# A change to a kernel

A Trainium2 kernel in Tile. Each change is traced through the code before it is run; then its result is given, and at the end why.

## The reference

~~~python
import jax, jax.numpy as jnp
from jax import lax
import numpy as np
D_MODEL = 1024
BATCH = 1
SEQ = 512
DEPTH = 2
CHUNK = 64
N_MIXERS = 2
HEAD_SIZE = 64
N_HEADS = D_MODEL // HEAD_SIZE
D_FF = 4 * D_MODEL
CONV_WIDTH = 3
D_DECAY_LORA = 64
D_AAA_LORA = 64
D_MV_LORA = 32
D_GATE_LORA = 160
N_CONV_LAYERS = (DEPTH + 1) // 2
N_RWKV_LAYERS = DEPTH // 2
N_VRES = max(N_RWKV_LAYERS - 1, 0)
N_MOD = 6
NORM_EPS = 1e-6
GN_EPS = 64e-5
kernel_name = "hybrid_shortconv_rwkv7_adaln_encoder"
def _rmsnorm(x, g):
    x32 = x.astype(jnp.float32)
    y = x32 * lax.rsqrt(jnp.mean(x32 * x32, axis=-1, keepdims=True) + NORM_EPS)
    return (y * g.astype(jnp.float32)).astype(x.dtype)
def _modulate(h, shift, scale):
    return h * (1 + scale[:, None, :]) + shift[:, None, :]
def _short_conv_mixer(h, w_in, conv_w, w_out):
    bch = h @ w_in
    b_gate, c_gate, hv = jnp.split(bch, 3, axis=-1)
    u = c_gate * hv
    conv = lax.conv_general_dilated(
        u, conv_w[:, None, :], window_strides=(1,),
        padding=[(CONV_WIDTH - 1, 0)],
        dimension_numbers=('NWC', 'WIO', 'NWC'),
        feature_group_count=D_MODEL)
    return (b_gate * conv) @ w_out
def _wkv7_scan(r, w, k, v, a, b):
    bsz, seq = r.shape[0], r.shape[1]
    def to_chunks(t):
        return t.transpose(1, 0, 2, 3).reshape(seq // CHUNK, CHUNK, bsz, N_HEADS, HEAD_SIZE)
    def frame_step(state, inp):
        r_t, w_t, k_t, v_t, a_t, b_t = inp
        sa = jnp.einsum('bhvk,bhk->bhv', state, a_t)
        state = (state * w_t[:, :, None, :]
                 + sa[..., None] * b_t[:, :, None, :]
                 + v_t[..., None] * k_t[:, :, None, :])
        y_t = jnp.einsum('bhvk,bhk->bhv', state, r_t)
        return state, y_t
    def chunk_step(state, inp_chunk):
        return lax.scan(frame_step, state, inp_chunk)
    s0 = jnp.zeros((bsz, N_HEADS, HEAD_SIZE, HEAD_SIZE), jnp.float32)
    inputs = (to_chunks(r), to_chunks(w), to_chunks(k), to_chunks(v), to_chunks(a), to_chunks(b))
    _, y = lax.scan(chunk_step, s0, inputs)
    return y.reshape(seq, bsz, N_HEADS, HEAD_SIZE).transpose(1, 0, 2, 3)
def _rwkv7_mixer(h, v_first, vres, mu, w_rkv, w_o, w0, w1, w2, a0, a1, a2,
                 g1, g2, k_k, k_a, r_k, ln_w, ln_b):
    bsz, seq, d = h.shape
    h_prev = jnp.pad(h, ((0, 0), (1, 0), (0, 0)))[:, :-1]
    xx = h_prev - h
    xr, xw, xk, xv, xa, xg = h[None] + xx[None] * mu[:, None, None, :]
    r, k, v = jnp.einsum('nbsd,nde->nbse', jnp.stack([xr, xk, xv]), w_rkv)
    w = -jax.nn.softplus(-(w0 + jnp.tanh(xw @ w1) @ w2)) - 0.5
    a = jax.nn.sigmoid(a0 + (xa @ a1) @ a2)
    g = jax.nn.sigmoid(xg @ g1) @ g2
    if vres is None:
        v_first = v
    else:
        v0, v1, v2 = vres
        v = v + (v_first - v) * jax.nn.sigmoid(v0 + (xv @ v1) @ v2)
    def heads(t):
        return t.reshape(bsz, seq, N_HEADS, HEAD_SIZE).astype(jnp.float32)
    kk = heads(k * k_k)
    kk = kk / jnp.maximum(jnp.sqrt(jnp.sum(kk * kk, axis=-1, keepdims=True)), 1e-12)
    k = k * (1 + (a - 1) * k_a)
    rh, kh, vh, ah = heads(r), heads(k), heads(v), heads(a)
    decay = jnp.exp(-jnp.exp(heads(w)))
    y = _wkv7_scan(rh, decay, kh, vh, -kk, kk * ah)
    mean = jnp.mean(y, axis=-1, keepdims=True)
    var = jnp.mean(jnp.square(y - mean), axis=-1, keepdims=True)
    y = (y - mean) * lax.rsqrt(var + GN_EPS)
    y = y * ln_w.reshape(N_HEADS, HEAD_SIZE) + ln_b.reshape(N_HEADS, HEAD_SIZE)
    bonus = jnp.sum(rh * kh * r_k, axis=-1, keepdims=True) * vh
    out = ((y + bonus).reshape(bsz, seq, d).astype(h.dtype) * g) @ w_o
    return out, v_first
def setup_inputs(seed: int = 0) -> dict:
    key = jax.random.key(seed)
    ks = iter(jax.random.split(key, 40))
    D = D_MODEL
    nrm = lambda shape, s: jax.random.normal(next(ks), shape, jnp.float32) * s
    uni = lambda shape, lo, hi: jax.random.uniform(next(ks), shape, jnp.float32, lo, hi)
    NC, NR, NV = N_CONV_LAYERS, N_RWKV_LAYERS, N_VRES
    return {
        "x": nrm((BATCH, SEQ, D), 1.0),
        "c": nrm((BATCH, D), 1.0),
        "norm_g": 1.0 + nrm((DEPTH, 2, D), 0.05),
        "final_g": 1.0 + nrm((D,), 0.05),
        "ada_w": nrm((DEPTH, D, N_MOD * D), 0.5 * D ** -0.5),
        "ada_b": nrm((DEPTH, N_MOD * D), 0.02),
        "conv_w_in": nrm((NC, D, 3 * D), D ** -0.5),
        "conv_w": nrm((NC, CONV_WIDTH, D), CONV_WIDTH ** -0.5),
        "conv_w_out": nrm((NC, D, D), D ** -0.5),
        "rw_mu": uni((NR, 6, D), 0.0, 1.0),
        "rw_w_rkv": nrm((NR, 3, D, D), D ** -0.5),
        "rw_w_o": nrm((NR, D, D), D ** -0.5),
        "rw_w0": uni((NR, D), -6.5, -1.5),
        "rw_w1": nrm((NR, D, D_DECAY_LORA), D ** -0.5),
        "rw_w2": nrm((NR, D_DECAY_LORA, D), 0.1 * D_DECAY_LORA ** -0.5),
        "rw_a0": nrm((NR, D), 0.1),
        "rw_a1": nrm((NR, D, D_AAA_LORA), D ** -0.5),
        "rw_a2": nrm((NR, D_AAA_LORA, D), 0.1 * D_AAA_LORA ** -0.5),
        "rw_g1": nrm((NR, D, D_GATE_LORA), D ** -0.5),
        "rw_g2": nrm((NR, D_GATE_LORA, D), D_GATE_LORA ** -0.5),
        "rw_k_k": 0.85 + nrm((NR, D), 0.05),
        "rw_k_a": 1.0 + nrm((NR, D), 0.05),
        "rw_r_k": nrm((NR, N_HEADS, HEAD_SIZE), 0.1),
        "rw_ln_w": 1.0 + nrm((NR, D), 0.05),
        "rw_ln_b": nrm((NR, D), 0.02),
        "rw_v0": 1.0 + nrm((NV, D), 0.1),
        "rw_v1": nrm((NV, D, D_MV_LORA), D ** -0.5),
        "rw_v2": nrm((NV, D_MV_LORA, D), 0.1 * D_MV_LORA ** -0.5),
        "mlp_w1": nrm((DEPTH, D, D_FF), D ** -0.5),
        "mlp_w2": nrm((DEPTH, D_FF, D), D_FF ** -0.5),
    }
def reference(x, c, norm_g, final_g, ada_w, ada_b, conv_w_in, conv_w, conv_w_out,
              rw_mu, rw_w_rkv, rw_w_o, rw_w0, rw_w1, rw_w2, rw_a0, rw_a1, rw_a2,
              rw_g1, rw_g2, rw_k_k, rw_k_a, rw_r_k, rw_ln_w, rw_ln_b,
              rw_v0, rw_v1, rw_v2, mlp_w1, mlp_w2):
    c_act = jax.nn.silu(c)
    v_first = None
    for i in range(DEPTH):
        mod = c_act @ ada_w[i] + ada_b[i]
        sh1, sc1, gt1, sh2, sc2, gt2 = jnp.split(mod, N_MOD, axis=-1)
        h = _modulate(_rmsnorm(x, norm_g[i, 0]), sh1, sc1)
        j = i // N_MIXERS
        if i % N_MIXERS == 0:
            y = _short_conv_mixer(h, conv_w_in[j], conv_w[j], conv_w_out[j])
        else:
            vres = None if v_first is None else (rw_v0[j - 1], rw_v1[j - 1], rw_v2[j - 1])
            y, v_first = _rwkv7_mixer(
                h, v_first, vres, rw_mu[j], rw_w_rkv[j], rw_w_o[j], rw_w0[j], rw_w1[j],
                rw_w2[j], rw_a0[j], rw_a1[j], rw_a2[j], rw_g1[j], rw_g2[j], rw_k_k[j],
                rw_k_a[j], rw_r_k[j], rw_ln_w[j], rw_ln_b[j])
        x = x + gt1[:, None, :] * y
        h = _modulate(_rmsnorm(x, norm_g[i, 1]), sh2, sc2)
        x = x + gt2[:, None, :] * (jnp.square(jax.nn.relu(h @ mlp_w1[i])) @ mlp_w2[i])
    return _rmsnorm(x, final_g)
_drawn_inputs = setup_inputs
def setup_inputs(seed=0):
    import zlib
    import numpy as np
    out = dict(_drawn_inputs(seed))
    spreads = {}
    factors = {'rw_w1': 8.0,
     'rw_w2': 8.0,
     'rw_a0': 8.0,
     'rw_a1': 8.0,
     'rw_a2': 8.0,
     'rw_k_k': 3.521,
     'rw_k_a': 3.091,
     'rw_ln_w': 8.0,
     'rw_ln_b': 29.266}
    for name, (base, spread) in spreads.items():
        noise = np.random.default_rng([zlib.crc32(name.encode()), seed]).standard_normal(out[name].shape)
        drawn = base * np.exp(spread * noise) if base else spread * noise
        out[name] = __import__('jax').numpy.asarray(drawn.astype(out[name].dtype))
    for name, factor in factors.items():
        out[name] = (out[name] * factor).astype(out[name].dtype)
    return out
~~~

## The kernel

This version passes the check below. Parts that the changes do not touch are left out, as marked.

~~~python
import math
from contextlib import ExitStack
import concourse.bass as bass
import concourse.tile as tile
from concourse import mybir
from concourse.masks import make_identity
from concourse._compat import with_exitstack
F32 = mybir.dt.float32
F32R = mybir.dt.float32r
AF = mybir.ActivationFunctionType
ALU = mybir.AluOpType
PSUM = bass.MemoryType.PSUM
DRAM = bass.MemoryType.DRAM
P = 128
D = 1024
T = 512
KB = D // P
NFF = 4
C0 = math.exp(-0.5)
NBIG, NTMP, NRAW, NCV = 36, 8, 2, 3
# ... lines 21 to 26 stand in the diff
    ["ng00", "ng01", "ng10", "ng11", "fg"]
    + [f"ab{l}{v}" for l in range(2) for v in range(6)]
    + ["cw0", "cw1", "cw2"] + [f"mu{i}" for i in range(6)]
    + ["w0", "a0", "kk", "ka", "rk", "lnw", "lnb"])}
NVEC = len(VEC)
@with_exitstack
def trunk(ctx: ExitStack, tc: tile.TileContext, x_in, vec_in, c_in, ada0, ada, cin_a, wmain,
          l1_in, g1_in, l2_in, g2_in, out, stop=None):
    nc = tc.nc
    V, A, G, PE = nc.vector, nc.scalar, nc.gpsimd, nc.tensor
    const = ctx.enter_context(tc.tile_pool(name="const", bufs=1))
    ps = ctx.enter_context(tc.tile_pool(name="ps", bufs=8, space=PSUM))
    dram = ctx.enter_context(tc.tile_pool(name="dram", bufs=1, space=DRAM))
# ... lines 40 to 44 left out
    def bank(shape=(P, T)):
        return ps.tile(list(shape), F32, tag="ps", name=f"ps{uid()}")
    def sm(shape, bufs=2):
        return const.tile(list(shape), F32, tag="s" + "_".join(map(str, shape)), name=f"sm{uid()}", bufs=bufs)
    def big(shape=(P, 2, T), dt=F32R):
        return pool.tile(list(shape), dt, tag="b", name=f"b{uid()}", bufs=NBIG)
    def wtile(shape):
        return pool.tile(list(shape), F32R, tag="w", name=f"w{uid()}", bufs=2 * NCV)
    def tmp(dt=F32):
        return pool.tile([P, T], dt, tag="t", name=f"t{uid()}", bufs=NTMP)
    def pair():
        t = big()
        return t[:, 0], t[:, 1]
    def blocks():
        t = [big(dt=F32) for _ in range(KB // 2)]
        return [t[k // 2][:, k % 2] for k in range(KB)]
    x = blocks()
    vec = const.tile([P, NVEC * KB], F32, name="vec")
    cb = big((P, D), F32)
    junk = big((P, D), F32)
    cr, cs = (big((P, D), F32)[0:1] for _ in range(2))
# ... lines 66 to 69 left out
    def vv(n, k=None):
        o = VEC[n] * KB
        return vec[:, o:o + KB] if k is None else vec[:, o + k:o + k + 1]
    ident = const.tile([P, P], F32, name="ident")
# ... lines 74 to 86 left out
    wst = dict(raw={}, cv={}, nraw=0, ncv=0, pos=0, behind=None)
    NW = wmain.shape[0]
    def split(dst_hi, dst_lo, src, eng=None):
        A.copy(dst_hi, src)
        return (eng or V).tensor_tensor(dst_lo, src, dst_hi.bitcast(F32), op=ALU.subtract)
# ... lines 92 to 102 left out
    def w_conv(upto, spare=False):
        while wst["ncv"] < min(upto, NW):
            i = wst["ncv"]
            w_raw(i + 1)
            hi, lo = ((big if spare else wtile)((P, KB, P)) for _ in range(2))
            wst["last"] = split(hi, lo, wst["raw"].pop(i), G if spare else None)
            wst["cv"][i] = (hi, lo)
            wst["ncv"] += 1
    def w_take(n):
        i = wst["pos"]
        wst["pos"] += n
        w_conv(i + n)
        return [wst["cv"].pop(i + q) for q in range(n)]
    def w_ahead():
        w_conv(wst["pos"] + NCV - 1)
        w_raw(wst["pos"] + NCV - 1 + NRAW - 1)
    FULL = slice(0, T)
    HALVES = [slice(0, T // 2), slice(T // 2, T)]
    def passes(dst, whi, wlo, ahi, alo, start, stop):
        PE.matmul(dst, whi, ahi, start=start, stop=False)
        PE.matmul(dst, whi, alo, start=False, stop=False)
        return PE.matmul(dst, wlo, ahi, start=False, stop=stop)
    def linear(n, acts, norm=None):
        ws = w_take(n)
        pt = [bank() for _ in range(n)]
        for sl in HALVES if norm else (FULL,):
            for k in range(KB):
                if norm and sl.start:
                    norm.block(k, sl)
                hi, lo = acts[k]
                for i in range(n):
                    passes(pt[i][:, sl], ws[i][0][:, k, :], ws[i][1][:, k, :], hi[:, sl], lo[:, sl],
                           k == 0, k == KB - 1)
                if norm and sl.start == 0 and k == KCHAIN:
                    norm.chain(HALVES[1])
        w_ahead()
        return pt
# ... lines 140 to 145 left out
        for _ in range(n):
# ... lines 147 to 168 left out
    def rstd_bcast(acc, sl):
        n = (sl.stop - sl.start) // P
        pt = bank((P, n))
# ... lines 172 to 180 left out
        pb = bank((P, n * P))
        PE.matmul(pb, ones, dg[:, :n, :], start=True, stop=True)
        return pb
    def h_block(k, sl, pb, g, sh, hi, lo=None):
# ... lines 185 to 190 left out
    class Norm:
        def __init__(self, l, s, acc, split_h=True):
            self.l, self.s, self.acc, self.split_h, self.h, self.pb = l, s, acc, split_h, None, {}
        def chain(self, sl):
            l, s = self.l, self.s
            if self.h is None:
                self.g = const.tile([P, KB], F32, name=f"gs{l}{s}")
                V.scalar_tensor_tensor(self.g, mods[l, 3 * s + 1], 1.0, vv(f"ng{l}{s}"), op0=ALU.add, op1=ALU.mult)
                self.h = [pair() for _ in range(KB)] if self.split_h else blocks()
            self.pb[sl.start] = rstd_bcast(self.acc, sl)
# ... lines 201 to 208 left out
    class FinalNorm:
        def __init__(self, acc):
            self.acc = acc
        def chain(self, sl):
            self.pb = rstd_bcast(self.acc, sl)
# ... lines 214 to 238 left out
        pt = [bank() for _ in range(n)]
# ... lines 240 to 274 left out
    def keep_warm(n, after=None):
        for _ in range(n):
# ... lines 277 to 293 left out
    with tc.manual_schedule(engines={mybir.EngineType.PE, mybir.EngineType.DVE, mybir.EngineType.Activation}):
        A.activation(cs, cr, AF.Sigmoid)
        V.tensor_tensor(cs, cr, cs, op=ALU.mult)
# ... lines 297 to 313 left out
        A.activation(sd, pm, AF.Sqrt, scale=1.0 / D, bias=epsn)
        V.reciprocal(sd, sd)
        pb = bank()
# ... lines 317 to 325 left out
        for k in range(KB):
# ... lines 327 to 331 left out
            whi, wlo = w
# ... lines 333 to 347 left out
    for j in range(KB):
        pc, pv, pg = [pts[3 * j + i] if 3 * j + i < NPRE else linear(1, h)[0] for i in range(3)]
# ... lines 350 to 352 left out
        V.tensor_tensor(u, cs, pv, op=ALU.mult)
        t = tmp()
        A.activation(t, u, AF.Identity, scale=vv("cw2", j))
        V.scalar_tensor_tensor(t[:, 1:], u[:, :T - 1], vv("cw1", j), t[:, 1:], op0=ALU.mult, op1=ALU.add)
        V.scalar_tensor_tensor(t[:, 2:], u[:, :T - 2], vv("cw0", j), t[:, 2:], op0=ALU.mult, op1=ALU.add)
        V.tensor_tensor(t, t, pg, op=ALU.mult)
# ... lines 359 to 366 left out
    blk = const.tile([P, P], F32, name="blk")
# ... lines 368 to 375 left out
        G.affine_select(out=mk[:, i], in_=mk[:, i], pattern=[[1, P]], compare_op=op, fill=0.0, base=0,
                        channel_multiplier=-1)
# ... lines 378 to 386 left out
    def mix(n, k, sl, hi=None, lo=None, eng=None, split_now=True, eng_u=None):
        w = sl.stop - sl.start
        o = int(sl.start == 0)
        t = tmp()
        if eng_u is not None:
            eng_u.tensor_scalar(t[:, :w], h[k][:, sl], omu[:, n, k:k + 1], None, op0=ALU.mult)
        else:
            A.activation(t[:, :w], h[k][:, sl], AF.Identity, scale=omu[:, n, k:k + 1])
        def rest():
            V.scalar_tensor_tensor(t[:, o:w], h[k][:, sl.start + o - 1:sl.stop - 1], vv(f"mu{n}", k), t[:, o:w],
                                   op0=ALU.mult, op1=ALU.add)
            if hi is None:
                return t
            split(hi[:, sl], lo[:, sl], t[:, :w], eng)
        return rest() if split_now else rest
    class Mixed(Norm):
# ... lines 403 to 405 left out
        def start(self, k, sl):
            if not self.xk:
                h[:] = self.h
                self.xk.extend(pair() for _ in range(KB))
            super().start(k, sl)
            return mix(2, k, sl, *self.xk[k], eng=G, split_now=False, eng_u=(V, None)[k % 2])
# ... lines 412 to 415 left out
    NCH = T // 64
    xs = dram.tile([P, KB, T], F32, name="xs")
    for k in range(KB):
        nc.sync.dma_start(xs[:, k], x[k])
    def load(*srcs):
        t = big(dt=F32).rearrange("p a b -> p (a b)")
        for r0, src in srcs:
            nc.sync.dma_start(t[r0:r0 + src.shape[0], :src.shape[1]], src)
        return t
    def narrow(src, reps):
        t = big((P, KB, P), F32)
        n = src.shape[1] // KB
# ... lines 428 to 442 stand in the diff
                PE.matmul(kkps[:, b, j, :], sq[:, b * P:(b + 1) * P], blk[:, 0:P:64], start=True, stop=True)
        late.append(norms)
    def flush(n):
# ... lines 446 to 452 stand in the diff
            n, k = steps[mixed_n[0]]
# ... lines 454 to 533 stand in the diff
            PE.matmul(pw, w2h[:, ms], wa, start=True, stop=False)
# ... lines 535 to 568 stand in the diff
            V.tensor_tensor(bt, bt, ei, op=ALU.mult)
            V.scalar_tensor_tensor(bt, al, -1.0, bt, op0=ALU.mult, op1=ALU.mult)
            al3 = al.rearrange("p (c t) -> p c t", t=64)
            V.tensor_tensor(al3[:, :, 1:], al3[:, :, 1:], e3[:, :, :63], op=ALU.mult)
            G.tensor_tensor(m, m, ei, op=ALU.mult)
            V.tensor_tensor(kt, kt, m, op=ALU.mult)
        def chunk_matrix(j):
            al, bt = ar[j][:, 0], kb[j][:, 1]
            pab = bank((P, NCH, 64))
            for c in range(NCH):
                for hh in range(2):
                    hr, cs = slice(64 * hh, 64 * hh + 64), slice(64 * c, 64 * c + 64)
                    PE.matmul(pab[hr, c], bt[hr, cs], al[hr, cs], start=True, stop=True)
# ... lines 582 to 600 stand in the diff
            X = big((P, 32, 32), F32)
            nc.sync.dma_start(X, sc1[:, 32 * q:32 * q + 32, 32 * q:32 * q + 32])
            Xs.append(X)
        s1u = sc1.rearrange("(g u r) s t -> s r g u t", r=2, g=4)
        s2u = sc2.rearrange("q (g u r) s t -> q s r g u t", r=2, g=4)
        for g in range(4):
            for par in range(2):
                o = 64 * par
                G.memset(TT[g][o + 32:o + 64, :, 0:32], 0.0)
                nc.sync.dma_start(TT[g][o:o + 32, :, 32:], s1u[0:32, par, g, :, 32:])
        tms = [tmp() for _ in range(3)]
        def substitute(t, after):
            for eng, q, c0, c1, tm in ((V, 0, 0, 32, tms[0]), (V, 1, 0, 24, tms[1]), (G, 1, 24, 32, tms[2])):
                X, c0 = Xs[q], max(c0, t + 1)
                if c0 < c1:
                    w = c1 - c0
                    tv = tm[:, :t * w].rearrange("p (s c) -> p s c", c=w)
                    m = eng.tensor_tensor(tv, X[:, :t, t:t + 1].broadcast_to([P, t, w]),
                                          X[:, t:t + 1, c0:c1].broadcast_to([P, t, w]), op=ALU.mult)
                    if after is not None and eng is V:
                        behind(m, after)
                    eng.tensor_tensor(X[:, :t, c0:c1], X[:, :t, c0:c1], tv, op=ALU.add)
        def inverted():
            for q in range(2):
                X = Xs[q]
                G.memset(X.rearrange("p s t -> p (s t)")[:, 0:1024:33], 1.0)
# ... lines 627 to 631 left out
        def rows_of(hh, other=False):
            o = 64 * (hh ^ other)
            return slice(o, o + 64)
        cuts = [slice(64 * c, 64 * c + 64) for c in range(NCH)]
        He, Arb, BK, SV, pY = {}, {}, {}, {}, {}
        ob = [None] * KB
        gate = [rm]
        def held(ins):
            behind(ins, gate[0])
        def begin(g):
            for hh in range(2):
                BK[g, hh] = big((P, 2, NCH, 64), F32)
                SV[g, hh] = big((P, 2, NCH, 64), F32)
                held(G.memset(SV[g, hh][rows_of(hh), :, 0], 0.0))
            Arb[g] = big((P, 2, NCH, 64), F32)
            if g:
                even(g)
        def even(g):
# ... lines 650 to 673 stand in the diff
            pw = bank((P, 16, 32))
            for u in range(16):
                for o in (0, 64):
                    PE.matmul(pw[o + 32:o + 64, u], TT[g][o:o + 32, u, 32:], T1[o:o + 32, u], start=True, stop=True)
            W1 = tmp().rearrange("p (u t) -> p u t", t=32)
            for o in (0, 64):
                A.copy(W1[o + 32:o + 64], pw[o + 32:o + 64])
            yield 1.0
            pt = bank((P, 16, 32))
            for u in range(16):
                for o in (0, 64):
                    PE.matmul(pt[o:o + 32, u], W1[o + 32:o + 64, u], TT[g][o + 32:o + 64, u, 32:], start=True, stop=True)
            for o in (0, 64):
                A.copy(TT[g][o:o + 32, :, 32:], pt[o:o + 32])
            yield 1.0
        def turned(j, n, src):
            g, p = j // 2, j % 2
            pt = bank((P, 4, P))
            for b in range(4):
                if n < 2:
                    PE.transpose(out=pt[:, b], in_=src[:, b * P:(b + 1) * P], identity=ident)
                else:
                    PE.matmul(pt[:, b], src[:, b * P:(b + 1) * P], cen, start=True, stop=True)
            st = tmp().rearrange("p (b f) -> p b f", f=P)
            A.copy(st, pt)
            for hh in range(2):
                dst = (BK if n < 2 else SV)[g, hh][rows_of(hh, n > 0), p].rearrange("p (b r) f -> p b r f", r=2)
                for par in range(2):
                    held(nc.sync.dma_start(dst[:, :, par], st[rows_of(par), :, 64 * hh:64 * hh + 64]))
        def rotated(j, n, src):
            g, p = j // 2, j % 2
            st = tmp()
            V.transpose(st, src)
            st = st.rearrange("p (c r f) -> p c r f", r=2, f=32)
            for hh in range(2):
                o = rows_of(hh, n > 0).start
                for r in range(2):
                    for a in range(2):
# ... lines 712 to 727 stand in the diff
                        r = rows_of(hh)
                        PE.matmul(prb[r, c], bt[r, cuts[c]], H[hh][r, 1, cuts[c]], start=True, stop=True)
                    if c % 4 == 3:
                        yield 0.85
                held(V.tensor_tensor(Arb[g][:, p], prb, mask[:, 1].unsqueeze(1).broadcast_to([P, NCH, 64]),
                                     op=ALU.mult))
                for q in range(2):
                    pk = bank((P, 4, 2, 64))
                    for c in range(4):
                        for hh in range(2):
                            r = rows_of(hh)
                            cs = cuts[4 * q + c]
                            PE.matmul(pk[rows_of(hh, True), c], kt[r, cs], H[hh][r, :, cs], start=True, stop=True)
                        if c % 2:
                            yield 0.67
                    for hh in range(2):
                        o = rows_of(hh, True)
                        dst = H[hh][o].rearrange("p n (c t) -> p n c t", t=64)[:, :, 4 * q:4 * q + 4]
                        V.tensor_tensor(dst, pk[o].rearrange("p c n t -> p n c t"),
                                        mask[o].unsqueeze(2).broadcast_to([64, 2, 4, 64]), op=ALU.mult)
                kbv = kb[j].rearrange("p n (c t) -> p n c t", t=64)
                (V if g else G).tensor_tensor(kbv, kbv, eend[g][:, p].unsqueeze(1).unsqueeze(3).broadcast_to([P, 2, NCH, 64]),
                                op=ALU.mult)
            for p in range(2):
                j = 2 * g + p
# ... lines 753 to 764 stand in the diff
            if c == 0:
                for p in range(2):
                    pY[js[p]] = bank()
            pt = bank((P, 4, 2, 64))
            for p in range(2):
                for hh in range(2):
                    PE.matmul(pt[rows_of(hh), 0, p], H(p, hh)[:, 0, cuts[c]], SV[g, hh][:, p, c], start=True, stop=True)
            W = pool.tile([P, 2, 64], F32, tag="wc", name=f"wc{uid()}", bufs=2)
            wc = V.tensor_copy(W, pt[:, 0])
            if c == 0:
                gate[0] = wc
            UV = pool.tile([P, 2, 2, 64], F32, tag="uv", name=f"uv{uid()}", bufs=3)
            for hh in range(2):
                o = rows_of(hh, True)
                behind(A.copy(UV[o, hh], SV[g, hh][o, :, c]), wc)
                if 0 < c < NCH - 1:
                    r = rows_of(hh)
                    G.tensor_tensor(SV[g, hh][r, :, c + 1], SV[g, hh][r, :, c],
                                    eend[g][r, :, c:c + 1].broadcast_to([64, 2, 64]), op=ALU.mult)
# ... lines 784 to 786 left out
            for p in range(2):
                for hh in range(2):
                    r = rows_of(hh)
                    PE.matmul(pt[r, 1, p], TT[g][r, 8 * p + c], W[r, p], start=True, stop=True)
            V.tensor_copy(UV[0:64, 0], pt[0:64, 1])
            A.copy(UV[64:, 1], pt[64:, 1])
            fill(budget[1])
            if c < NCH - 1:
                for p in range(2):
                    for hh in range(2):
                        PE.matmul(pt[rows_of(hh), 2, p], BK[g, hh][:, p, c], UV[:, hh, p], start=True, stop=True)
# ... lines 798 to 809 left out
        def post(g):
# ... lines 811 to 818 left out
            for p in range(2):
                for b in range(4):
                    PE.matmul(pv[:, b, p], sqs[p][:, b * P:(b + 1) * P], blk[:, 0:P:64], start=True, stop=True)
            sd = const.tile([P, 4, 2, 2], F32, name=f"sd{g}")
            A.activation(sd, pv, AF.Sqrt, bias=epsg)
            V.reciprocal(sd, sd)
            for p in range(2):
                A.copy(sqs[p].rearrange("p (b h m) -> p b h m", b=4, h=2),
                       sd[:, :, p].unsqueeze(3).broadcast_to([P, 4, 2, 64]))
            yield 2.0
            yield 1.5
            for p in range(2):
                j = 2 * g + p
                pb = bank()
                for b in range(4):
                    PE.transpose(out=pb[:, b * P:(b + 1) * P], in_=sqs[p][:, b * P:(b + 1) * P], identity=ident)
                yw = sqs[p]
                A.activation(yw, pY[j], AF.Identity, scale=vv("lnw", j))
                V.tensor_tensor(yw, yw, pb, op=ALU.mult)
                V.scalar_tensor_tensor(yw, yw, vv("lnb", j), vt[j], op0=ALU.add, op1=ALU.add)
                V.tensor_tensor(yw, yw, gts[p], op=ALU.mult)
                ob[j] = pair()
                split(*ob[j], yw)
                yield 0.6
        def o_part(g, nxt=None):
            ws = w_take(2)
            gt = mods[1, 2]
            def mm(pt, m, sl):
                for i in range(2):
                    hi, lo = ob[2 * g + i]
                    passes(pt[:, sl], ws[i][0][:, m], ws[i][1][:, m], hi[:, sl], lo[:, sl], i == 0, i == 1)
            fin = nxt is not None
            for m in range(KB - NLAST * fin):
                pt = bank()
                mm(pt, m, FULL)
                residual(pt, m, FULL, gt)
                if fin:
                    add_sq(nxt.acc, m, FULL)
                yield 1.3
            if fin:
                last_tiles(lambda pt, i, sl: mm(pt, KB - NLAST + i, sl), gt, nxt)
            else:
                w_conv(wst["pos"] + 2)
# ... lines 862 to 867 stand in the diff
                left[0] += budget
                while left[0] > 0:
                    c = next(gn, None)
                    if c is None:
                        return
                    left[0] -= c
# ... lines 874 to 902 stand in the diff
            fill(1e9)
        filler([post(NG - 1), o_part(NG - 2)])(1e9)
    n11 = Norm(1, 1, new_acc())
    filler([o_part(NG - 1, n11)])(1e9)
    if stop == "rwkv":
        return dump()
    fin = mlp(1, n11, lambda acc: FinalNorm(acc))
    fin.chain(HALVES[1])
# ... lines 911 to 915 left out
def _layout(inp):
# ... lines 917 to 919 left out
    d["x"] = f("x")[0].T.reshape(KB, P, T).transpose(1, 0, 2).reshape(P, KB * T)
    d["c"] = f("c")
    vs = {"ng00": f("norm_g")[0, 0], "ng01": f("norm_g")[0, 1], "ng10": f("norm_g")[1, 0],
          "ng11": f("norm_g")[1, 1], "fg": f("final_g"),
          "w0": f("rw_w0")[0], "a0": f("rw_a0")[0], "kk": f("rw_k_k")[0], "ka": f("rw_k_a")[0],
          "rk": f("rw_r_k")[0].reshape(-1), "lnw": f("rw_ln_w")[0], "lnb": f("rw_ln_b")[0]}
    for l in range(2):
        for v in range(6):
            vs[f"ab{l}{v}"] = f("ada_b")[l, v * D:(v + 1) * D]
# ... lines 929 to 932 left out
    d["vec"] = np.concatenate([vs[n].reshape(KB, P).T for n in VEC], axis=1)
    aw = f("ada_w").transpose(0, 2, 1).reshape(2, 6, KB, P, D)
    d["ada0"] = aw[0, 0:2].transpose(1, 0, 2, 3)
    d["ada"] = np.concatenate([aw[0, 2:].reshape(4 * KB, P, D), aw[1].reshape(6 * KB, P, D)])
    def cols(w):
        m = w.shape[1] // P
        return w.reshape(KB, P, m, P).transpose(2, 1, 0, 3).reshape(m, P, KB * P)
    ci = cols(f("conv_w_in")[0])
# ... lines 941 to 943 left out
    tiles = order[NPRE:]
    tiles += list(cols(f("conv_w_out")[0]))
    def mlp(l):
        up = cols(f("mlp_w1")[l])
        r = []
        for q in range(NFF):
            r += list(up[q * KB:(q + 1) * KB])
            r += list(cols(f("mlp_w2")[l, q * D:(q + 1) * D]))
# ... lines 952 to 958 stand in the diff
    d["l1"] = np.concatenate([f(n)[0].reshape(KB, P, 64).transpose(1, 0, 2).reshape(P, KB * 64) for n in ("rw_w1", "rw_a1")], 1)
    g1v = f("rw_g1")[0].reshape(KB, P, 160).transpose(1, 0, 2)
    d["g1"] = np.concatenate([g1v[:, :, :P].reshape(P, KB * P), g1v[:, :, P:].reshape(P, KB * 32)], 1)
    d["l2"] = np.concatenate([f("rw_w2")[0], f("rw_a2")[0]], 0)
    d["g2"] = f("rw_g2")[0]
    return {k: np.ascontiguousarray(d[k]) for k in _INS}
def kernel(**inputs):
    import numpy as _np
    import concourse.bacc as _bacc
    from concourse.bass_utils import run_bass_kernel_spmd as _run
    nc = _bacc.Bacc("TRN2", target_bir_lowering=False, num_devices=1)
    arrays, args = {}, []
    for n, a in _layout(inputs).items():
        arrays[f"in_{n}"] = a
        args.append(nc.dram_tensor(f"in_{n}", a.shape, mybir.dt.from_np(a.dtype), kind="ExternalInput").ap())
    args.append(nc.dram_tensor("out_0", (P, KB * T), F32, kind="ExternalOutput").ap())
# ... lines 975 to 978 left out
    return _np.ascontiguousarray(o.reshape(P, KB, T).transpose(2, 1, 0).reshape(1, T, D))
~~~

## The check

Each version is built for the chip and then run in the instruction-level simulator with its race detector on. The run must end, and the outputs must be finite and agree with the reference within bounds. A version can fail by a data race, a semaphore race, a deadlock, NaN or inf, wrong values, a read of memory that it has not written, or a refusal by the build. The simulator fills memory that was never written with NaN and refuses most reads of bytes that still belong to an earlier tile. Tile gives a tile its slot at its first write; tiles of one tag take their slots in the order in which the code first writes them, while other ready work may be reordered; a deadlock over slots is found when the kernel is built.

## Change 1, to the kernel above

~~~diff
--- before.py
+++ after.py
@@ -21,6 +21,7 @@
 NPRE, NLAST, NFIRST, KCHAIN = 7, 3, 3, 2
 NAHEAD, JINV, NWARM = 3, 1, 3
 MANUAL = {mybir.EngineType.PE}
+NKEY, RORDER = 5, (4, 5, 6, 7, 0, 1, 2, 3)
 NORM_EPS = 1e-6
 GN_EPS = 64e-5
 VEC = {n: i for i, n in enumerate(
@@ -428,15 +429,17 @@
         for r in range(reps):
             nc.sync.dma_start(t[:, :, r * n:(r + 1) * n], src.rearrange("p (k m) -> p k m", m=n))
         return t
-    kb = []
+    kb, ar = {}, {}
     kkps = bank((P, 4, KB, 2))
-    last = [None]
-    late = []
+    rn = const.tile([P, 4, KB, 2], F32, name="rn")
+    late, nkey = [], [0]
     def key(pt):
-        j = len(kb)
-        kb.append(big(dt=F32))
+        j = nkey[0]
+        nkey[0] += 1
+        if j not in kb:
+            kb[j] = big(dt=F32)
         A.copy(kb[j][:, 0], pt)
-        sq = kb[j][:, 1]
+        sq = ar[j][:, 0] if j in ar else kb[j][:, 1]
         A.activation(sq, pt, AF.Square, scale=vv("kk", j))
         def norms():
             for b in range(4):
@@ -446,7 +449,13 @@
         while late and n:
             late.pop(0)()
             n -= 1
-    steps = [(n, k) for n in (5, 1, 4) for k in range(KB)]
+    def inv_norms(j0, j1):
+        flush(KB)
+        r = rn[:, :, j0:j1]
+        A.activation(r, kkps[:, :, j0:j1], AF.Sqrt)
+        V.tensor_scalar(r, r, 1e-12, None, op0=ALU.max)
+        V.reciprocal(r, r)
+    steps = [(n, k) for n in (1, 4, 5) for k in range(KB)]
     mixed, mixed_n = {}, [0]
     def mix_ahead(upto):
         while mixed_n[0] < min(upto, len(steps)):
@@ -454,80 +463,47 @@
             mixed[n, k] = mix(n, k, FULL)
             mixed_n[0] += 1
     def lora_step(n, k, outs):
-        mix_ahead(steps.index((n, k)) + 1 + NAHEAD)
+        i = steps.index((n, k))
+        mix_ahead(min(i + 1 + NAHEAD, KB * (i // KB + 1 + (n == 1))))
         t = mixed.pop((n, k))
         for pt, w in outs:
             PE.matmul(pt, w[:, k], t, start=k == 0, stop=k == KB - 1)
     def key_tile():
-        mix_ahead(mixed_n[0] + 1)
         key(linear(1, n10.xk)[0])
-    wl = {5: [narrow(g1_in[:, :D], 1), narrow(g1_in[:, D:], 4)],
-          1: [narrow(l1_in[:, :KB * 64], 2)], 4: [narrow(l1_in[:, KB * 64:], 2)]}
+    wl = {1: [narrow(l1_in[:, :KB * 64], 2)], 4: [narrow(l1_in[:, KB * 64:], 2)]}
     pts = linear(NFIRST, n10.xk, n10)
-    g2r, g3r = load((0, g2_in[0:P])), load(*((32 * r, g2_in[P:160]) for r in range(3)))
     w2r, a2r = (load((0, l2_in[64 * i:64 * i + 64]), (64, l2_in[64 * i:64 * i + 64])) for i in range(2))
     mix_ahead(NAHEAD)
     for pt in pts:
         key(pt)
     gs = dram.tile([P, KB, T], F32, name="gs")
+    sp = dram.tile([KB // 2, 2, P, 2 * T], F32, name="sp")
     with tc.manual_schedule(engines=MANUAL):
-        outs = [(bank(), w) for w in wl[5]]
-        for k in range(KB):
-            if k % 4 == 0:
-                key_tile()
-            lora_step(5, k, outs)
-        (pga, _), (pgb, _) = outs
-        gahl, gb3 = pair(), tmp(F32R)
-        gt_ = tmp()
-        A.activation(gt_, pga, AF.Sigmoid)
-        split(*gahl, gt_)
-        gt_ = tmp()
-        A.activation(gt_[0:96], pgb[0:96], AF.Sigmoid)
-        A.copy(gb3[0:96], gt_[0:96])
-        V.tensor_tensor(gb3[32:64], gt_[32:64], gb3[32:64].bitcast(F32), op=ALU.subtract)
-        g2h, g2l, g3 = big((P, D)), big((P, D)), big((P, D))
-        split(g2h, g2l, g2r)
-        A.copy(g3[0:96], g3r[0:96])
-        V.tensor_tensor(g3[64:96], g3r[64:96], g3[64:96].bitcast(F32), op=ALU.subtract)
         w2h, a2h, l2l = big((P, D)), big((P, D)), big((P, D))
         A.copy(w2h, w2r)
         A.copy(a2h, a2r)
         V.tensor_tensor(l2l[0:64], w2r[0:64], w2h[0:64].bitcast(F32), op=ALU.subtract)
         V.tensor_tensor(l2l[64:], a2r[64:], a2h[64:].bitcast(F32), op=ALU.subtract)
-        lora, xr = {}, []
+        lora = {}
+        wahl = big()
+        wa, aa = wahl[:, 0], wahl[:, 1]
         for n in (1, 4):
             lora[n] = bank()
             for k in range(KB):
-                if (n, k) in ((1, 0), (1, 4), (4, 0)):
+                lora_step(n, k, [(lora[n], wl[n][0])])
+                if k % 2:
+                    flush(1)
+                if k == 3 and nkey[0] < NKEY:
                     key_tile()
-                lora_step(n, k, [(lora[n], wl[n][0])])
-                if n == 4:
-                    flush(1)
-                if n == 4:
-                    xr.append(pair())
-                    mix(0, k, FULL, *xr[k])
-        flush(KB)
-        rn = const.tile([P, 4, KB, 2], F32, name="rn")
-        A.activation(rn, kkps, AF.Sqrt)
-        V.tensor_scalar(rn, rn, 1e-12, None, op0=ALU.max)
-        V.reciprocal(rn, rn)
-        wahl = big()
-        wa, aa = wahl[:, 0], wahl[:, 1]
-        wt = tmp()
-        A.activation(wt, lora[1], AF.Tanh)
-        A.copy(wa, wt)
-        V.tensor_tensor(wa[64:], wt[64:], wa[64:].bitcast(F32), op=ALU.subtract)
+            if n == 1:
+                wt = tmp()
+                A.activation(wt, lora[1], AF.Tanh)
+                A.copy(wa, wt)
+                V.tensor_tensor(wa[64:], wt[64:], wa[64:].bitcast(F32), op=ALU.subtract)
         A.copy(aa, lora[4])
         V.tensor_tensor(aa[0:64], lora[4][0:64], aa[0:64].bitcast(F32), op=ALU.subtract)
-        for j in range(KB):
-            ms = slice(j * P, (j + 1) * P)
-            pg = bank()
-            passes(pg, g2h[:, ms], g2l[:, ms], *gahl, True, False)
-            PE.matmul(pg, g3[0:96, ms], gb3[0:96], start=False, stop=True)
-            gt_ = tmp()
-            V.tensor_copy(gt_, pg)
-            nc.sync.dma_start(gs[:, j], gt_)
-        ar = []
+        flush(KB)
+        wl[5] = [narrow(g1_in[:, :D], 1), narrow(g1_in[:, D:], 4)]
         for j in range(KB):
             ms = slice(j * P, (j + 1) * P)
             pw, pa = bank(), bank()
@@ -535,34 +511,38 @@
             PE.matmul(pw, l2l[0:64, ms], wa[0:64], start=False, stop=True)
             PE.matmul(pa, a2h[:, ms], aa, start=True, stop=False)
             PE.matmul(pa, l2l[64:, ms], aa[64:], start=False, stop=True)
-            ar.append(big(dt=F32))
+            ar[j] = big(dt=F32)
+            if j not in kb:
+                kb[j] = big(dt=F32)
             A.activation(ar[j][:, 1], pw, AF.Sigmoid, bias=vv("w0", j))
             sg = A.activation(kb[j][:, 1], pa, AF.Sigmoid, bias=vv("a0", j))
-            if j == KB // 2 - 1:
-                pr = linear(1, xr)[0]
+            if j == 3:
+                key_tile()
+            flush(KB)
+        inv_norms(0, NKEY)
         eend = [const.tile([P, 2, NCH], F32, name=f"eend{g}") for g in range(KB // 2)]
         sc1 = dram.tile([P, 64, 64], F32, name="sc1")
         sc2 = dram.tile([2, P, 32, 32], F32, name="sc2")
-        xv = [pair() for _ in range(KB)]
-        rbs = []
+        rbs = {}
         def repeat_norms(j):
-            if j < KB:
-                rbs.append(tmp())
-                A.copy(rbs[-1].rearrange("p (b h m) -> p b h m", b=4, h=2),
-                       rn[:, :, j, :].unsqueeze(3).broadcast_to([P, 4, 2, 64]))
-        def scaled(j):
+            rbs[j] = tmp()
+            A.copy(rbs[j].rearrange("p (b h m) -> p b h m", b=4, h=2),
+                   rn[:, :, j, :].unsqueeze(3).broadcast_to([P, 4, 2, 64]))
+        def scaled(j, ahead=True):
             al, e, kt, bt = ar[j][:, 0], ar[j][:, 1], kb[j][:, 0], kb[j][:, 1]
+            if j not in rbs:
+                repeat_norms(j)
             V.tensor_tensor_scan(e, cmask, e, 0.0, op0=ALU.mult, op1=ALU.add)
             ei = tmp()
             behind(A.activation(ei, e, AF.Exp, scale=C0), sg)
             A.activation(e, e, AF.Exp, scale=-C0)
             e3 = e.rearrange("p (c t) -> p c t", t=64)
             A.copy(eend[j // 2][:, j % 2], e3[:, :, 63])
-            rb = rbs.pop(0)
             pb = bank()
             for b in range(4):
-                PE.transpose(out=pb[:, b * P:(b + 1) * P], in_=rb[:, b * P:(b + 1) * P], identity=ident)
-            repeat_norms(j + 1)
+                PE.transpose(out=pb[:, b * P:(b + 1) * P], in_=rbs[j][:, b * P:(b + 1) * P], identity=ident)
+            if ahead:
+                repeat_norms(j + 1)
             V.scalar_tensor_tensor(al, kt, vv("kk", j), pb, op0=ALU.mult, op1=ALU.mult)
             m = tmp()
             A.activation(m, bt, AF.Identity, scale=vv("ka", j), bias=oka[:, j:j + 1])
@@ -582,19 +562,68 @@
             ab = tmp().rearrange("p (c t) -> p c t", t=64)
             V.tensor_tensor(ab, pab, mask[:, 0].unsqueeze(1).broadcast_to([P, NCH, 64]), op=ALU.mult)
             nc.sync.dma_start(sc1.rearrange("(j g r) s t -> (r s) j g t", j=KB, r=2)[:, j], ab)
-        repeat_norms(0)
-        nxv = 0
+        outs = [(bank(), w) for w in wl[5]]
+        g2r, g3r = load((0, g2_in[0:P])), load(*((32 * r, g2_in[P:160]) for r in range(3)))
+        g2h, g2l, g3 = big((P, D)), big((P, D)), big((P, D))
+        split(g2h, g2l, g2r)
+        A.copy(g3[0:96], g3r[0:96])
+        V.tensor_tensor(g3[64:96], g3r[64:96], g3[64:96].bitcast(F32), op=ALU.subtract)
+        scaled(0)
+        key_tile()
+        scaled(1)
+        chunk_matrix(0)
+        key_tile()
+        flush(KB)
+        scaled(2)
+        chunk_matrix(1)
+        mix_ahead(2 * KB + NAHEAD)
+        inv_norms(NKEY, KB)
+        xr = []
+        for k in range(KB):
+            lora_step(5, k, outs)
+            xr.append(pair())
+            mix(0, k, FULL, *xr[k], eng=G)
+            if k in (2, 6):
+                scaled(3 + k // 4)
+                chunk_matrix(2 + k // 4)
+        (pga, _), (pgb, _) = outs
+        gahl, gb3 = pair(), tmp(F32R)
+        gt_ = tmp()
+        A.activation(gt_, pga, AF.Sigmoid)
+        split(*gahl, gt_)
+        gt_ = tmp()
+        A.activation(gt_[0:96], pgb[0:96], AF.Sigmoid)
+        A.copy(gb3[0:96], gt_[0:96])
+        V.tensor_tensor(gb3[32:64], gt_[32:64], gb3[32:64].bitcast(F32), op=ALU.subtract)
+        nr = [0]
+        def r_tile():
+            j = RORDER[nr[0]]
+            nr[0] += 1
+            pr = linear(1, xr)[0]
+            return j, V.tensor_tensor(ar[j][:, 1], ar[j][:, 1], pr, op=ALU.mult)
+        def spill(j):
+            for i, t in enumerate((kb[j], ar[j])):
+                nc.sync.dma_start(sp[j - KB // 2, i], t.rearrange("p n t -> p (n t)"))
+        scaled(5)
+        chunk_matrix(4)
+        j, _ = r_tile()
         for j in range(KB):
-            scaled(j)
-            rj = pr
-            pr = linear(1, xr if j + 1 < KB else xv)[0]
-            rm = V.tensor_tensor(ar[j][:, 1], ar[j][:, 1], rj, op=ALU.mult)
-            while nxv < KB and nxv < (j + 1) * 1.3:
-                mix(3, nxv, FULL, *xv[nxv], eng=G)
-                nxv += 1
-            if j:
-                chunk_matrix(j - 1)
-        chunk_matrix(KB - 1)
+            ms = slice(j * P, (j + 1) * P)
+            pg = bank()
+            passes(pg, g2h[:, ms], g2l[:, ms], *gahl, True, False)
+            PE.matmul(pg, g3[0:96, ms], gb3[0:96], start=False, stop=True)
+            gt_ = tmp()
+            A.copy(gt_, pg)
+            nc.sync.dma_start(gs[:, j], gt_)
+            if j == 3:
+                scaled(6)
+                chunk_matrix(5)
+        spill(4)
+        scaled(7, False)
+        chunk_matrix(6)
+        j, rm = r_tile()
+        spill(j)
+        chunk_matrix(7)
         TT = [big((P, 16, 64), F32) for _ in range(4)]
         Xs = []
         for q in range(2):
@@ -650,24 +679,65 @@
             for p in range(2):
                 j = 2 * g + p
                 He[j] = big(dt=F32)
-                held(nc.sync.dma_start(He[j][0:64], ar[j][0:64]))
+                if g < KB // 4:
+                    held(nc.sync.dma_start(He[j][0:64], ar[j][0:64]))
+                    continue
+                held(nc.sync.dma_start(He[j][0:64].rearrange("p n t -> p (n t)"), sp[j - KB // 2, 1, 0:64]))
+                kb[j], ar[j] = big(dt=F32), big(dt=F32)
+                for i, t in enumerate((kb[j], ar[j])):
+                    held(nc.sync.dma_start(t.rearrange("p n t -> p (n t)"), sp[j - KB // 2, i]))
         even(0)
-        vt = blocks()
         t = 30
         work = lambda t: 150 + t * (31 - t) if t > 0 else 0
         total, done = sum(map(work, range(31))), 0
-        for j in range(KB):
-            if j:
-                pr = linear(1, xv)[0]
-            gate[0] = A.copy(vt[j], pr)
+        xv = []
+        for i in range(2, KB):
+            j, rm = r_tile()
+            gate[0] = rm
+            if j >= KB // 2:
+                spill(j)
             after = wst["last"]
-            while t > 0 and j >= JINV and done + work(t) / 2 < total * (j - JINV + 1) / (7 - JINV):
+            while t > 0 and done + work(t) / 2 < total * (i - 1) / (KB - 2):
                 substitute(t, after)
                 after = None
                 done += work(t)
                 t -= 1
                 if t == 0:
                     inverted()
+            while i >= 4 and len(xv) < (i - 3) * 2:
+                xv.append(pair())
+                mix(3, len(xv) - 1, FULL, *xv[-1], eng=G)
+        even(0)
+        vt, bo = {}, {}
+        def v_tile(j):
+            w_conv(wst["pos"] + 1)
+            (whi, wlo), = w_take(1)
+            pt = bank()
+            for k in range(KB):
+                passes(pt, whi[:, k, :], wlo[:, k, :], *xv[k], k == 0, k == KB - 1)
+                yield 0.65
+            w_ahead()
+            if j % 2 == 0:
+                t = big(dt=F32)
+                vt[j], vt[j + 1] = t[:, 0], t[:, 1]
+            held(A.copy(vt[j], pt))
+        def v_tiles(g):
+            j = 2 * g
+            yield from v_tile(j)
+            second = v_tile(j + 1)
+            for i in range(3):
+                yield next(second)
+            turned(j, 2, vt[j])
+            yield 0.9
+            yield from second
+            yield 0.3
+            turned(j + 1, 2, vt[j + 1])
+            yield 0.9
+            for j in (j, j + 1):
+                pbn = bank()
+                PE.matmul(pbn, blk, bo.pop(j), start=True, stop=True)
+                V.tensor_tensor(vt[j], vt[j], pbn, op=ALU.mult)
+                yield 0.86
         def inverse_level(g):
             T1 = tmp().rearrange("p (u t) -> p u t", t=32)
             V.transpose(T1, TT[g][:, :, 0:32])
@@ -712,16 +782,12 @@
                         held(nc.sync.dma_start(BK[g, hh][o + 32 * r:o + 32 * r + 32, p, :, 32 * a:32 * a + 32],
                                                st[64 * hh + 32 * a:64 * hh + 32 * a + 32, :, r]))
         def prestage(g):
-            bos = []
             for p in range(2):
                 j = 2 * g + p
                 al, rt, kt, bt = ar[j][:, 0], ar[j][:, 1], kb[j][:, 0], kb[j][:, 1]
                 H = He[j], ar[j]
-                bo = tmp()
-                bos.append(bo)
-                V.scalar_tensor_tensor(bo, rt, vv("rk", j), kt, op0=ALU.mult, op1=ALU.mult)
-                turned(j, 2, vt[j])
-                yield 0.9
+                bo[j] = tmp()
+                V.scalar_tensor_tensor(bo[j], rt, vv("rk", j), kt, op0=ALU.mult, op1=ALU.mult)
                 prb = bank((P, NCH, 64))
                 for c in range(NCH):
                     for hh in range(2):
@@ -753,12 +819,6 @@
                 for n in range(2):
                     (rotated if g else turned)(j, n, kb[j][:, 1 - n])
                     yield 0.2 if g else 0.6
-            for p in range(2):
-                j = 2 * g + p
-                pbn = bank()
-                PE.matmul(pbn, blk, bos[p], start=True, stop=True)
-                V.tensor_tensor(vt[j], vt[j], pbn, op=ALU.mult)
-                yield 0.86
         def step(g, c, fill, budget, ready):
             js = (2 * g, 2 * g + 1)
             H = lambda p, hh: He[js[p]] if hh == 0 else ar[js[p]]
@@ -862,6 +922,16 @@
         def chain(*gens):
             for gn in gens:
                 yield from gn
+        def merge(a, ca, b, cb):
+            at, live = [0.0, 0.0], [a, b]
+            while live[0] or live[1]:
+                i = 0 if live[1] is None or live[0] and at[0] / ca <= at[1] / cb else 1
+                c = next(live[i], None)
+                if c is None:
+                    live[i] = None
+                else:
+                    at[i] += c
+                    yield c
         def filler(gens):
             gn, left = chain(*gens), [0.0]
             def fill(budget):
@@ -874,29 +944,29 @@
             return fill
         NG = KB // 2
         begin(0)
-        filler([prestage(0), inverse_level(0)])(1e9)
+        filler([prestage(0), v_tiles(0), inverse_level(0)])(1e9)
+        def x_back():
+            x[:] = blocks()
+            for k in range(KB):
+                held(nc.sync.dma_start(x[k], xs[:, k]))
+            yield 0
         for g in range(NG):
-            cost, gens = 0.0, []
-            if g == 0:
-                gens += [inverse_level(i) for i in range(1, NG)]
-                cost += 6.0
+            gens, cost = [], 0.0
             if g:
-                gens += [post(g - 1)]
+                gens.append(post(g - 1))
                 cost += 4.7
             if g + 1 < NG:
-                gens += [prestage(g + 1)]
-                cost += 14.6
-            if g == NG - 1:
+                gens = [merge(chain(*gens, inverse_level(g + 1), prestage(g + 1)), cost + 3.5 + 9.6, v_tiles(g + 1), 14.0)]
+                cost += 3.5 + 9.6 + 14.0
+                if g == NG - 2:
+                    gens.append(x_back())
+            else:
                 gens += [o_part(0), o_part(1)]
                 cost += 20.8
             fill = filler(gens)
             def ready():
                 if g + 1 < NG:
                     begin(g + 1)
-                if g == NG - 2:
-                    x[:] = blocks()
-                    for k in range(KB):
-                        held(nc.sync.dma_start(x[k], xs[:, k]))
             f = cost / NCH / 2.5
             for c in range(NCH):
                 step(g, c, fill, (f, f, 0.5 * f), ready)
@@ -952,7 +1022,8 @@
         return r
     tiles += mlp(0)
     for i in (1, 0, 2):
-        tiles += list(cols(f("rw_w_rkv")[0, i]))
+        w = cols(f("rw_w_rkv")[0, i])
+        tiles += [w[j] for j in (RORDER if i == 0 else range(KB))]
     tiles += list(f("rw_w_o")[0].reshape(KB, P, D))
     tiles += mlp(1)
     d["wmain"] = np.stack(tiles)
~~~

### Trace

1. Hunks in order.
 - Constants NKEY and RORDER are added.
 - `kb` and `ar` become dicts; `rn` moves up; `key` may put its squares into `ar[j][:, 0]`.
 - `inv_norms` is added; `steps` goes 1, 4, 5 and the mix-ahead limit changes.
 - The gate lora moves after the w/a loop; key tiles are spread out; `rbs` becomes a dict.
 - Scaling, chunk matrices, r tiles and gate output are interleaved. DRAM `sp` [4,2,P,1024] takes `kb`/`ar` of tiles 4 to 7 (tag "b").
 - `even` reloads from `sp` for g>=2, and `even(0)` appears a second time. The v tiles become generators.
 - `bo` becomes a dict; `merge` and `x_back` are added; r weights are reordered in `_layout`.

2. Does every key tile get its weight? `linear(NFIRST…)` gives keys 0,1,2. At k==3 with n=1, nkey=3<5 gives key 3; with n=4, nkey=4<5 gives key 4. `if j == 3: key_tile()` gives key 5; the two calls after `scaled(0)` and `scaled(1)` give 6 and 7. Eight in all. Then r: one tile before the gate loop, one after it, and six with `for i in range(2, KB)`, in the order 4,5,6,7,0,1,2,3. `_layout` writes r columns in RORDER between k and v. The counts match.

3. Are squares overwritten before their norm matmul? Keys 0 to 4 use `kb[j][:, 1]`; `flush(KB)` precedes the w/a loop that puts the sigmoid there. Key 5 arrives in trip j=3 with `ar[5]` absent, so it uses `kb[5][:, 1]`; the `flush(KB)` of that trip reads it before trip 5 overwrites it. In trip 5 `if j not in kb` keeps the tile. Keys 6 and 7 find `ar[j]` present and use `ar[j][:, 0]`, which nothing has filled; `scaled(6)` and `scaled(7)` write `al` there later, after the flush. No square is lost.

4. Is `rn` ready? `inv_norms(0, 5)` flushes and reads `kkps[:, :, 0:5]`, all written. `scaled(0)` creates rbs 0 and 1, `scaled(1)` rbs 2, `scaled(2)` rbs 3. `inv_norms(5, 8)` stands before the loop in which `scaled(4)` creates rbs 5. `scaled(7, False)` avoids rbs 8. Later `start=True` matmuls into the kkps bank clear bits, not data, as the Trainium skill's PSUM page states, and nothing accumulates there.

5. Lora mixing. For n=1 the limit is KB*2=16, for n=4 it is 16, for n=5 it is 24. At i=15 all 16 are mixed and none of group 5. `mix_ahead(2 * KB + NAHEAD)` makes 19, then `lora_step(5, 0)` raises it to 20. Each pop finds its key. Tag "t" at k=2: three mixed remain, plus ei, rbs 4 and m: 6 of 8.

6. Order of scaled, chunk, r and spill. k=2: `scaled(3)`, `chunk_matrix(2)`; k=6: `scaled(4)`, `chunk_matrix(3)`. Then scaled 5, chunk 4, r tile 4. The gate loop reuses `j`, but `spill(4)` is literal. Inside it scaled 6 and chunk 5 run; then scaled 7, chunk 6, r tile 5, spill 5, chunk 7. Chunk j always precedes spill j, and every r multiply follows its `scaled`. `sp[j - 4, i]` receives [P,1024], and all of both tiles has been written.

7. Two `even(0)` calls. The first copies `ar[0][0:64]` before r tile 0 has multiplied it, which would be wrong data. But `He[j] = big(dt=F32)` in the second call, after the r loop, replaces the name; that copy reads the finished r. The first pair is only written, so its slots come back; the later r multiply waits as a write after that read. Wasted work, not a wrong value.

8. Tag "b", 36 slots. The passing code reached 32 by xr 8, xv 8, kb 8, ar 8. New w/a loop end: h 4, xk 8, w2h/a2h/l2l 3, wahl 1, wl5 2, kb 8, ar 8 = 34. After it the four lora tiles go; g2 loads and splits give 35. With xk gone, xr makes 33 and gahl 34. At the r loop: h 4, xr 8, kb 6, ar 6, TT 4, Xs 2 = 30, and the dead He pair 32. Spills 6 and 7 bring 26; xv adds 6 by i=6, and the last two come after the last read of xr.

9. During the steps. g=0: xv 8, kb 2 (0 and 1 end with prestage 0), ar 4, TT 4, He 2, BK 2, SV 2, Arb 1, vt 1 = 26; `begin(1)` adds 7, vt 1: 34. g=1: xv 8, ar 2, TT 3, He/BK/SV/Arb 7, vt 2 = 22; `begin(2)` adds 11 = 33, ob 2, vt 1, less the old vt: 35. g=2: xv 8, ar 2, 7, TT 2, vt 2, ob 2 = 23; `begin(3)` 11 = 34; ob 2 and a new vt, less the old vt, = 36. `x_back` runs after the merge, when xv's 8 are free. It fits exactly. The allocation of `sqs` and `gts` in `post` is left out, so that margin is unseen.

10. Does `bo.pop(j)` ever precede its creation? v_tiles reaches it after 5.2+1.95+0.9+3.25+0.3+0.9 = 12.5 of 14, ratio 0.893. `merge` lets it resume only when the chain is beyond 0.893; for g=0 that is 11.7 of 13.1. The second `bo` is made about 4.4 to 4.8 into prestage, at roughly 8. It exists. If one generator ends, `live[1] is None or live[0] and …` picks the other.

11. PSUM, 8 banks. While `post` runs: pY 4, step pt 1, v pt 1, post's bank 1 = 7. `turned` inside the second v tile falls at 0.51 of v, after post at about 0.26: pY 2, step 1, v 2, chain 1 = 6. No cycle shows.

12. SV/BK names. `turned(j, 2, …)` needs `SV[g+1]`, made in `begin` through `ready`; its call site is in left-out lines. The prestage start moves to c 1 for g=0 and to c 3 for g=1 and 2. For g=0 `begin(0)` is explicit.

13. Weights and legality. `v_tile` takes one weight, `w_ahead` after it keeps two converted ahead: three pairs, six "w" slots. `mix(…, eng=G)` touches only SBUF. `r_tile` reads one PSUM input. `x_back` yields 0 and `fill(1e9)` drains it before `o_part` reads x.

14. Weighing: no certain fault was found. The riskiest access is the read of `He[0]`, whose first copy is stale; the second `even(0)` closes it. The remaining risk is the exact 36-slot fit in g=2 with `post` partly unseen, which would give a deadlock. A pass is forecast.

Verdict before the run: it passes the check (chance of passing: 73 in 100).

### Result

The version passed the check.

## Why change 1 passed

A near version produced NaN or inf:

~~~text
NonfiniteError: ps1190_7537 has 562 nonfinite elements, 6.8603515625%
~~~

From that version to this one:

~~~diff
--- before.py
+++ after.py
@@ -519,4 +519,5 @@
             if j == 3:
                 key_tile()
+            flush(KB)
         inv_norms(0, NKEY)
         eend = [const.tile([P, 2, NCH], F32, name=f"eend{g}") for g in range(KB // 2)]
~~~

The most fragile place is the square of key 5. The `key_tile()` under `if j == 3:` finds no `ar[5]`, so `sq` is `kb[5][:, 1]`, and its norm matmuls are only queued in `late`. Trip 5 writes `A.activation(kb[j][:, 1], pa, AF.Sigmoid, ...)` over the same bytes. `flush(KB)` inside the loop issues the matmuls in trip 3, before that write.

The near version lacks that line. Its next flush is in `inv_norms(0, NKEY)`, after trip 7, so the matmuls are traced after the sigmoid and sum sigmoids for key 5. Tile orders accesses as written, so no race is reported: the bytes are valid but hold other data. The rule comes from the code: a deferred reader must be issued before the next write of its bytes.

Sigmoids sum to less than 64 per head, likely far below the squares of scaled keys. The inverse norm is then too large, the normalised key behind `al` and `bt` no longer has unit length, and the recurrence likely grows until it overflows. The message fits: 562 of 8192 elements is 6.8603515625%, and 8192 is the size of `pt[0:64, 1]`, `pt[64:, 1]` or `pt[r, 2]` in `step`. Which read it was is not printed.

Keys 0 to 4 are covered by the `flush(KB)` before the loop, and keys 6 and 7 use `ar[j][:, 0]`.

The trace in hindsight. The forecast was right. Step 3 decided it: it named `kb[5][:, 1]`, trip 5's overwrite and the flush that stands between them. Two counts are false. Step 8 says "gahl 34": the preceding 33 includes the two tiles of `wl[5]`, and `gahl` is first written after the last matmul on `pga`, by which time `wl[5][0]` has been read for the last time, so at most 33. Step 10 puts the second `bo` at roughly 8 by taking the cost constant 3.5, but `inverse_level` yields 1.0 twice, so for g=0 it comes at about 2.0 + 4.4 = 6.4. There the chain ends at 2.0 + 9.56 = 11.56, short of 11.7, so `v_tiles` goes on to `bo.pop(j)` because the chain has ended, not because it passed 0.893; the conclusion stands. Step 9's exact 36 left out `sqs` and `gts` of `post`, and step 12 rested on the unseen call of `ready`; the pass settles both doubts for the build and the simulator, with no chip run.

To carry over. When a change queues reads in a list and moves the producers among new writers of the same tile, find for each queued read the flush that issues it, and check that it stands before the next write of those bytes. Dependency tracking follows the traced order and will not restore the intended one.
